# A change to a kernel

A Trainium2 kernel in raw Bass. Each change is traced through the code before it is run; then its result is given, and at the end why.

## The inputs

From the reference program:

~~~python
D_MODEL = 1024
BATCH = 1
SEQ = 128
DEPTH = 2
DEC_BATCH = 1
DEC_SEQ = 256
PAST_LEN = 128
GRID_W = 64
EPS = 1e-6
ATT_HEADS = 8
ATT_KV_HEADS = 2
HEAD_DIM = 64
ATT_GROUP = ATT_HEADS // ATT_KV_HEADS
ATT_W = ATT_HEADS * HEAD_DIM
KV_W = ATT_KV_HEADS * HEAD_DIM
ATT_COLS = ATT_W + 2 * KV_W
WINDOW = 128
BLK = 128
ROPE_BASE = 10000.0
RW_HEADS = 4
RW_HD = 64
RW_W = RW_HEADS * RW_HD
RW_W_RANK = 32
RW_A_RANK = 32
RW_G_RANK = 64
RW_COLS = 3 * RW_W + RW_W_RANK + RW_A_RANK + RW_G_RANK
RW_DECAY_SCALE = 0.606531
RW_GN_EPS = 64e-5
SSD_HEADS = 4
SSD_HD = 64
SSD_W = SSD_HEADS * SSD_HD
SSD_GROUPS = 2
SSD_STATE = 64
SSD_CONV_K = 3
SSD_CONV_DIM = SSD_W + 2 * SSD_GROUPS * SSD_STATE
SSD_CHUNK = 128
SSD_COLS = SSD_W + SSD_CONV_DIM + SSD_HEADS
IN_COLS = ATT_COLS + RW_COLS + SSD_COLS
MIX_W = ATT_W + RW_W + SSD_W
N_EXPERTS = 16
N_GROUPS = 4
EXP_PER_GROUP = N_EXPERTS // N_GROUPS
TOP_K = 2
D_FF = 256
MOE_BLK = 128
kernel_name = 'hybrid_diffusion_prefix_trunk_step'
~~~

The reference program's inputs, by name, type and shape:

~~~text
x_prompt: float32 [1, 128, 1024]
x_sample: float32 [1, 256, 1024]
cache_k: float32 [1, 2, 128, 2, 64]
cache_v: float32 [1, 2, 128, 2, 64]
state_rwkv: float32 [1, 2, 2, 4, 64, 64]
state_ssd: float32 [1, 2, 2, 4, 64, 64]
c: float32 [1, 1024]
c_ctx: float32 [1024]
w_mod: float32 [2, 1024, 6144]
b_mod: float32 [2, 6144]
norm1_w: float32 [2, 1024]
norm2_w: float32 [2, 1024]
w_in: float32 [2, 1024, 2436]
w_out: float32 [2, 1024, 1024]
q_norm_w: float32 [2, 64]
k_norm_w: float32 [2, 64]
attn_sink: float32 [2, 8]
rw_mu: float32 [2, 2, 896]
rw_w0: float32 [2, 2, 256]
rw_w_up: float32 [2, 2, 32, 256]
rw_a0: float32 [2, 2, 256]
rw_a_up: float32 [2, 2, 32, 256]
rw_g_up: float32 [2, 64, 256]
rw_k_k: float32 [2, 256]
rw_k_a: float32 [2, 256]
rw_r_k: float32 [2, 4, 64]
rw_ln_w: float32 [2, 256]
rw_ln_b: float32 [2, 256]
ssd_conv_w: float32 [2, 3, 512]
ssd_conv_b: float32 [2, 512]
ssd_dt_bias: float32 [2, 2, 4]
ssd_a_log: float32 [2, 2, 4]
ssd_d: float32 [2, 4]
ssd_norm_w: float32 [2, 256]
router_w: float32 [1024, 16]
router_bias: float32 [16]
exp_gate: float32 [2, 16, 1024, 256]
exp_up: float32 [2, 16, 1024, 256]
exp_down: float32 [2, 16, 256, 1024]
~~~

## The kernel

This version passes the check below. Parts that the changes do not touch are left out, as marked.

~~~python
import concourse.bass as bass
from concourse import mybir
from contextlib import ExitStack
DEPTH = 2
P = 128
D = 1024
KT = D // P
TILES = 3
COL = [0, P + 1, 2 * P + 1]
W = 3 * P + 1
LAT = COL[1]
SEGMENTS = [(0, 0, P), (1, LAT, W)]
# ... lines 13 to 16 left out
UQ, UK, UV, UR, URK, URV, ULORA, UZ, UX, UB, UC, UDT = 0, 4, 5, 6, 8, 10, 12, 13, 15, 17, 18, 19
U_TILES = 20
U_ORDER = [ULORA, URK, URK + 1, URV, URV + 1, UR, UR + 1] + list(range(UQ, UV + 1)) + list(range(UZ, UDT + 1))
U_PLACE = {c: n for n, c in enumerate(U_ORDER)}
DT_ROWS = 64
# ... lines 22 to 28 left out
ITEM = 2048
GATHERED = 4
MOD_ITEMS, IN_ITEMS, OUT_ITEMS = 24, 10, 4
DENSE_ITEMS = MOD_ITEMS + IN_ITEMS + OUT_ITEMS
# ... lines 33 to 43 stand in the diff
    queue = [(l, c) for l in range(DEPTH) for c in range(MOD_CHUNKS)]
    out = {}
    for l in range(DEPTH):
        for place in MOD_PLACES:
# ... lines 48 to 54 left out
    for at in [(m, x) for m in range(DEPTH) for x in MOD_PLACES]:
# ... lines 56 to 69 left out
RW_STEPS = ["matrices", "power1", "power2", "power3", "power4", "transpose", "cross0", "merge0", "cross1", "merge1"]
CHUNK = 64
CHUNKS = 2 * TILES
# ... lines 73 to 79 left out
def recurrence(q):
    out = [("values", q)]
    if q != 0:
# ... lines 83 to 88 stand in the diff
              4: [("factors", 2), ("factors", 3)] + recurrence(2) + recurrence(3)}
# ... lines 90 to 100 stand in the diff
def key_tiles(t):
    return 3 if t else 1
def columns(names):
    at, out = 0, {}
# ... lines 105 to 108 left out
LAYER_COLS, LAYER_N = columns([
# ... lines 110 to 113 left out
CONST_COLS, CONST_N = columns([
# ... lines 115 to 119 left out
def psum_plan():
    plan = []
    def g(consumer, *key):
        plan.append((key, consumer))
    def fill(l, place):
        for step in modulation_steps(l, place):
            g("a" if step[0] == "mod" else "v", *step)
    for l in range(DEPTH):
# ... lines 128 to 150 left out
        for step, t in ATT_STEPS:
# ... lines 152 to 163 left out
        for step, b in RW_ORDER:
# ... lines 165 to 196 left out
            elif step == "output":
                for d in range(2):
# ... lines 199 to 220 stand in the diff
        for n in range(KT):
            g("v", "out", l, n)
        g("a", "ms", l, 2)
        fill(l, "norm2")
# ... lines 225 to 268 left out
KEPT = 2
# ... lines 270 to 274 left out
    last, number = [None] * len(HOMES), [0] * len(HOMES)
    home, before, count, early = [], [], [], set()
# ... lines 277 to 280 left out
        at = order_of[stream[n][1]]
        lent = [l for l in range(DEPTH) if order_of["sc", l, 0, 0] < at <= order_of["out", l, 3]]
# ... lines 283 to 298 left out
        last[i] = n
# ... lines 300 to 303 left out
        after = []
# ... lines 305 to 316 left out
        first = [n for n in loads if stream[n][0][:2] == ("expert", l) and
                 (HOMES[home[n]][0] in ("sq", "hT") if before[n] is None else stream[before[n]][0][0] == "fixed")]
        at = sorted(loads.index(n) for n in first)
# ... lines 320 to 323 left out
def program(nc, a):
# ... lines 325 to 329 left out
    with ctx:
        def sb(name, n):
            return ctx.enter_context(nc.sbuf_tensor("sb_" + name, [P, n], fp32))
        def sem(name):
            return ctx.enter_context(nc.semaphore(name))
        def shaped(ap, *dims):
            names = [f"d{i}" for i in range(len(dims))]
            sizes = {k: v for k, v in zip(names[1:], dims[1:])}
            return ap.rearrange(f"p ({' '.join(names)}) -> p {' '.join(names)}", **sizes)
        ring = sb("ring", SLOTS * ITEM)
# ... lines 340 to 342 left out
        u_flat = sb("u", U_TILES * (W + 2))[:, :]
        u = shaped(u_flat, U_TILES, W + 2)
        sq_flat = sb("sq", KT * W)[:, :]
        sq = shaped(sq_flat, KT, W)
# ... lines 347 to 355 left out
        tmp = sb("tmp", 2 * W)
        mod_rows = [sb(f"mod_rows{i}", P) for i in range(2)]
        cols = sb("cols", 32)
        AREN = 13776
        arena = sb("arena", AREN)
        state_rw = [shaped(sb(f"state_rw{l}", 256)[:, :], 4, 64) for l in range(DEPTH)]
        state_ssd = [shaped(sb(f"state_ssd{l}", 256)[:, :], 4, 64) for l in range(DEPTH)]
        new_k = [sb(f"new_k{l}", P) for l in range(DEPTH)]
        new_v = [sb(f"new_v{l}", P) for l in range(DEPTH)]
        rows = ctx.enter_context(nc.sbuf_tensor("sb_rows", [P, 2 * TILES], mybir.dt.uint32))
        block_expert = ctx.enter_context(
            nc.sbuf_tensor("sb_block_expert", [P, MORE + 1], mybir.dt.int32))
# ... lines 368 to 376 left out
        def carve(base, *dims):
            n = 1
            for x in dims:
                n *= x
            assert base[1] + n <= base[2], (base, dims)
            ap = base[0][:, base[1]:base[1] + n]
            base[1] += n
            return shaped(ap, *dims) if len(dims) > 1 else ap
        mixed_r = o[:, 6:8, :]
        rw = [arena, 0, AREN]
        kdir = carve(rw, 2, W)
        gate_rw = carve(rw, 2, W)
        bonus = carve(rw, 2, W)
        y_rw = carve(rw, 2, W)
        rv_tm = carve(rw, 2, TILES, P)
        S = [[carve(rw, 4, 64) for _ in range(2)] for _ in range(2)]
# ... lines 393 to 396 left out
        reuse = rw[1]
# ... lines 398 to 406 left out
        lent = [ring, KEPT * ITEM, SLOTS * ITEM]
# ... lines 408 to 411 left out
        tail = [u_flat, 0, 13 * (W + 2)]
        probsT = carve(tail, 3, 8, P)
        tail[1] = tail[2] - 4 * W
        assert tail[1] >= 3 * 8 * P
        conv = carve(tail, 4, W)
        rw2 = [arena, reuse, AREN]
        tail = [u_flat, 0, 13 * (W + 2)]
        spare = [tmp, 0, 2 * W]
# ... lines 420 to 426 stand in the diff
        dt_t = small[:, lora_at:lora_at + W]
# ... lines 428 to 431 left out
        inv = [carve(tail, 4, 64) for _ in range(2)]
        invT = [carve(tail, 4, 64) for _ in RW_BATCHES]
        cross = [carve(spare, 4, 64) for _ in range(2)]
# ... lines 435 to 455 stand in the diff
        w12 = carve(mo, 2, TILES)
# ... lines 457 to 474 left out
        def C(name, rows=slice(0, P)):
            lo, hi = CONST_COLS[name]
            return consts[rows, lo:hi]
        def Lp(name, rows=slice(0, P)):
            lo, hi = LAYER_COLS[name]
            return small[rows, lo:hi]
        def Lc(name, i, rows=slice(0, P)):
            lo = LAYER_COLS[name][0]
            return small[rows, lo + i:lo + i + 1]
        def bc(ap, dim, n):
            ap = ap.unsqueeze(dim)
            shape = list(ap.shape)
            shape[dim] = n
            return ap.broadcast_to(shape)
# ... lines 489 to 497 left out
        psum_filled = sem("psum_filled")
# ... lines 499 to 501 left out
        def open_bank(pe, *key):
            n = index[key]
            assert n == opened[0], (key, plan[opened[0]])
            opened[0] += 1
            if n >= 8:
                old, consumer = plan[n - 8]
                pe.wait_ge(psum_read[consumer], read_no[old])
            return banks[n % 8]
        def filled(eng, *key):
            eng.wait_ge(psum_filled, index[key] + 1)
            return banks[index[key] % 8]
        def read(*key):
            consumer = plan[index[key]][1]
            released[consumer] += 1
            assert read_no[key] == released[consumer], key
            return psum_read[consumer]
        def taken(eng, *key):
            eng.wait_ge(psum_read[plan[index[key]][1]], read_no[key])
# ... lines 520 to 563 left out
        state_ready = sem("state_ready")
# ... lines 565 to 580 stand in the diff
        mix_ready = sem("mix_ready")
# ... lines 582 to 661 left out
        def _(pool):
            pool.wait_ge(zeros_set, 1)
            filled(pool, "u", 0, 3)
            pool.dma_start(x_slots.rearrange("(b p) c -> p b c", p=SLOT),
                           bc(o_flat[0:SLOT, 0:D], 1, BLOCKS)).then_inc(slots_cleared, 16)
            pool.dma_start(y_slots[EXPERTS * SLOT:, :].rearrange("(b p) c -> p b c", p=SLOT),
                           bc(o_flat[0:SLOT, 0:D], 1, BLOCKS - EXPERTS)).then_inc(slots_cleared, 16)
            for l in range(DEPTH):
                pool.wait_ge(kv_copied, 2 * (l + 1))
                pool.dma_start(a["new_k"][l], new_k[l][:, :]).then_inc(out_written, 16)
# ... lines 672 to 678 stand in the diff
                taken(pool, "hm", l, TILES - 1, 1)
# ... lines 680 to 728 left out
        HALVES = (slice(0, 64), slice(64, P))
        @block.tensor
        def _(pe):
# ... lines 732 to 737 left out
            def mm(out, lhsT, rhs, start=True, stop=True):
                return nc.tensor.matmul(out, lhsT, rhs, start=start, stop=stop, skip_group_check=True)
            def tr(out, in_, n=P):
                return nc.tensor.transpose(out, in_, C("ident")[0:n, 0:n])
# ... lines 742 to 754 left out
            def fill(l, place):
                for kind, ml, c in modulation_steps(l, place):
                    bank = open_bank(pe, kind, ml, c)
                    if kind == "mod":
                        if (ml, c) == (0, 0):
                            pe.wait_ge(cond_ready, 1)
                        for i in range(2):
                            item = shaped(next_item(), 4, 512)
                            for k in range(4):
                                for j in range(4):
                                    last = mm(bank[32 * j:32 * j + 32, 0:P], scond[:, 4 * i + k, :],
                                              item[:, k, j * P:(j + 1) * P], i + k == 0, i * k == 3)
                    else:
                        if (ml, c) == (0, 0):
                            pe.wait_ge(consts_loaded, 16)
                        taken(pe, "mod", ml, c)
                        last = tr(bank[:, 0:P], mod_rows[c % 2][:, 0:P])
                    last.then_inc(psum_filled, 1)
# ... lines 773 to 887 left out
            def eight(bank, at, lhsT, rhs):
                for j in range(4):
                    for q in HALVES:
# ... lines 891 to 900 stand in the diff
                pw, pwT = power[s][:, 0, :, :], power[s][:, 1, :, :]
                if step == "matrices":
# ... lines 903 to 905 left out
                    for i in range(2):
                        for k in range(2):
                            for c, q in enumerate(HALVES):
                                c0 = COL[t] + CHUNK * c
# ... lines 910 to 965 left out
            def recurrence_step(l, step, q):
# ... lines 967 to 1031 left out
                elif step == "output":
# ... lines 1033 to 1043 left out
                    if q:
                        bank = open_bank(pe, "yS", l, q)
                        for i in range(2):
                            for d in range(2):
                                for p in HALVES:
                                    at = (2 * d + i) * 64
# ... lines 1050 to 1125 stand in the diff
                for n in range(KT):
# ... lines 1127 to 1130 left out
            def moe(l):
# ... lines 1132 to 1139 left out
                for t in range(TILES):
                    for k in range(2):
# ... lines 1142 to 1145 left out
                        if (t, k) == (0, 0):
                            bank = open_bank(pe, "lgT", l)
                            taken(pe, "lg", l)
                            tr(bank[:, 0:32 * TILES], logits, 32 * TILES).then_inc(psum_filled, 1)
# ... lines 1150 to 1217 left out
                def more(b):
# ... lines 1219 to 1227 left out
                    with pe.Else():
                        first, end = block_groups(l, b)
                        pe.wait_ge(psum_filled, first)
                        for consumer in "av":
                            pe.wait_ge(psum_read[consumer], reads_before(consumer, first))
                        pe.nop().then_inc(psum_filled, end - first)
# ... lines 1234 to 1244 left out
            for l in range(DEPTH):
                fill(l, "start")
                mean_square(l, 1)
                in_projection(l)
# ... lines 1249 to 1256 stand in the diff
            assert opened[0] == len(plan)
        @block.scalar
        def _(act):
            chain = [0]
            def link(ins):
                chain[0] += 1
                ins.then_inc(chain_a, 1)
                act.wait_ge(chain_a, chain[0])
            def f(out, in_, func, **kw):
                return nc.scalar.activation(out, in_, func, **kw)
            def inverse_root(out, n, eps, *key):
                bank = filled(act, *key)
                link(f(out, bank[:, 0:W], ACT.Ln, bias=C(eps), scale=1.0 / n))
                f(out, out, ACT.Exp, scale=-0.5).then_inc(read(*key), 1)
# ... lines 1271 to 1276 left out
            def fill(l, place):
                for kind, ml, c in modulation_steps(l, place):
                    if kind == "modT":
                        continue
                    bank = filled(act, "mod", ml, c)
                    f(mod_rows[c % 2][:, 0:P], bank[:, 0:P], ACT.Copy).then_inc(read("mod", ml, c), 1)
# ... lines 1283 to 1357 left out
            def attention(l):
# ... lines 1359 to 1397 left out
                for step, t in ATT_STEPS:
                    if step == "scores":
# ... lines 1400 to 1404 left out
                        if t == 2:
                            ssd_steps(l)
                            act.wait_ge(conv_ready, l + 1)
                            f(u[:, UX:UDT, 1:W + 1], conv, ACT.Silu).then_inc(silu_ready, 1)
# ... lines 1409 to 1415 left out
            def ssd_steps(l):
# ... lines 1417 to 1419 left out
                link(f(dta[0:DT_ROWS, :], raw, ACT.Abs, bias=b1))
                f(z, raw, ACT.Relu, bias=b1)
                f(neg_a[0:DT_ROWS, 0:1], Lc("alog", 0, slice(0, DT_ROWS)), ACT.Exp)
# ... lines 1423 to 1434 stand in the diff
                    copy(power[s].rearrange("p k j n -> p (k j) n"), "p", l, b, int(step[-1]))
# ... lines 1436 to 1441 left out
                elif step == "values":
# ... lines 1443 to 1467 stand in the diff
                for t in range(TILES):
                    for k in range(2):
                        bank = filled(act, "hm", l, t, k)
                        f(h_tm[:, t, 512 * k:512 * k + 512], bank[:, :], ACT.Copy).then_inc(read("hm", l, t, k), 1)
# ... lines 1472 to 1481 left out
                def copy_tokens(b):
                    bank = filled(act, "xb", l, b)
                    f(xbT[:, b % GATHERED, :, :], shaped(bank[:, :], KT, SLOT), ACT.Copy).then_inc(read("xb", l, b), 1)
# ... lines 1485 to 1512 left out
            for l in range(DEPTH):
# ... lines 1514 to 1521 left out
                both = shaped(tmp[:, :], 2, W)
# ... lines 1523 to 1530 stand in the diff
        def _(dve):
            v = nc.vector
            chain = [0]
            def link(ins):
                chain[0] += 1
                ins.then_inc(chain_v, 1)
                dve.wait_ge(chain_v, chain[0])
            def tt(out, x, y, op):
                return v.tensor_tensor(out, x, y, op)
            def stt(out, x, s, y, op0, op1):
                return v.scalar_tensor_tensor(out, x, s, y, op0, op1)
# ... lines 1542 to 1555 left out
            def fill(l, place):
                for kind, ml, c in modulation_steps(l, place):
                    if kind == "mod":
                        continue
                    bank = filled(dve, "modT", ml, c)
                    out = mod[:, 4 * c:4 * c + 4, :]
                    bm = bc(C(f"bmod{ml}")[:, 4 * c:4 * c + 4], 2, 2)
                    tt(out, shaped(bank[:, 0:P], 4, 32)[:, :, 0:2], bm, ALU.add).then_inc(read("modT", ml, c), 1)
                    for scale, name, last_chunk in ((scale1, "n1", 3), (scale2, "n2", 9)):
                        if c == last_chunk:
                            taken(dve, "modT", ml, c)
                            sc = mod[:, 4 * c - 4:4 * c + 4, :]
                            link(stt(scale, sc, 1.0, bc(C(f"{name}_{ml}"), 2, 2), ALU.add, ALU.mult))
# ... lines 1569 to 1718 left out
            def first_states(l):
# ... lines 1720 to 1728 left out
# ... lines 1729 to 1738 stand in the diff
                def four(bank):
                    return shaped(bank[:, 0:256], 4, 64)
                if step == "matrices":
# ... lines 1742 to 1752 left out
                    tt(inv[s], power[s][:, 0, :, :], bc(C("ident64"), 1, 4), ALU.add).then_inc(matrices_ready, 1)
# ... lines 1754 to 1778 left out
            def recurrence_step(l, step, q):
# ... lines 1780 to 1810 left out
                elif step == "output":
# ... lines 1812 to 1821 left out
                    if q:
                        bank = filled(dve, "yS", l, q)
                        taken(dve, "y", l, q, 1)
                        for d in range(2):
                            c = chunk_of(q, d)
                            c0 = COL[c // 2] + CHUNK * (c % 2)
                            out = y_rw[:, :, c0:c0 + CHUNK]
                            last = tt(out, out, shaped(bank[:, d * P:d * P + P], 2, 64), ALU.add)
                        last.then_inc(read("yS", l, q), 1)
                        taken(dve, "yS", l, q)
            def rwkv_norm(l):
                last = v.memset(y_rw[:, :, P:LAT], 0.0)
                last.then_inc(gn_in_ready, 1)
                dve.wait_ge(gn_in_ready, l + 1)
                for i in range(2):
                    bank = filled(dve, "gnm", l, i)
# ... lines 1838 to 1843 stand in the diff
                    last = ts(y_rw[:, i, :], y_rw[:, i, :], Lc("lnw", i), Lc("lnb", i), ALU.mult, ALU.add)
# ... lines 1845 to 1853 stand in the diff
                    taken(dve, "u", l, U_PLACE[UX + j])
                for j in tiles:
                    last = ts(conv[:, j, :], u[:, UX + j, 1:W + 1], cw[:, 4 + j:5 + j], Lc("cb", j),
# ... lines 1857 to 1865 left out
            def ssd_steps(l):
# ... lines 1867 to 1876 left out
                for t in range(TILES):
                    c0 = COL[t]
# ... lines 1879 to 1959 stand in the diff
                for g, lo, hi in SEGMENTS:
                    last = stt(xT[:, n, lo:hi], bank[:, lo:hi], mod[:, first + n, g:g + 1], xT[:, n, lo:hi],
# ... lines 1962 to 2009 left out
                link(v.tensor_tensor_scan(ends, C("ones")[:, 0:16], nb, 0.0, ALU.mult, ALU.add))
# ... lines 2011 to 2099 left out
            for l in range(DEPTH):
# ... lines 2101 to 2140 left out
                ssd_steps(l)
# ... lines 2142 to 2149 stand in the diff
# ... lines 2150 to 2153 left out
def constants():
    import numpy as np
    i = np.arange(P)
    row, col = i[:, None], i[None, :]
    same = lambda n: (row // n == col // n).astype(np.float32)
# ... lines 2159 to 2240 left out
        def s(name, v, rows=slice(0, P)):
# ... lines 2242 to 2265 left out
        lo = LAYER_COLS["lora"][0]
# ... lines 2267 to 2279 left out
    for name, (lo, hi) in CONST_COLS.items():
# ... lines 2281 to 2294 left out
    rw = r["new_rw"].reshape(DEPTH, 2, 64, 2, 2, 64).transpose(0, 3, 4, 1, 5, 2).reshape(1, DEPTH, 2, 4, 64, 64)
# ... lines 2296 to 2298 left out
~~~

## The check

Each version is built for the chip and then run in the instruction-level simulator with its race detector on. The run must end, and the outputs must be finite and agree with the reference within bounds. A version can fail by a data race, a semaphore race, a deadlock, NaN or inf, wrong values, a read of memory that it has not written, or a refusal by the build. The simulator fills memory that was never written with NaN and refuses most reads of bytes that still belong to an earlier tile. The race detector takes semaphore waits and drains, with what follows from them, as order. Queue order serves between TensorE's matmuls and transposes, except in the row-tile case below; on another engine it does not order a compute instruction's write after an earlier compute instruction's read, whatever the distance. It also counts as data races, when nothing orders them, two engines on one PSUM bank and 32-partition quadrant, reads included; two matmuls from different row tiles of one tiling mode into one bank and quadrant; and two Pool instructions in which different Q7 cores both read or both write the same 16 partitions, the cores being counted from each operand's start partition. A wait on an engine's compute instruction covers its earlier compute instructions. Most reads of SBUF or PSUM bytes last written under another tensor's name are refused, padding included.

## Change 1, to the kernel above

~~~diff
--- before.py
+++ after.py
@@ -33,11 +33,11 @@
 LAYER_ITEMS = DENSE_ITEMS + EXPERTS * EXPERT_ITEMS
 SLOTS = 5
 MOD_CHUNKS = 12
-MOD_PLACES = ["start", "norm1", "sc0", "sc2", "pv1", "pv2", "ssd", "ys", "norm2", "rows", "tail"]
+MOD_PLACES = ["start", "norm1", "sc0", "sc2", "pv1", "pv2", "rw", "ssd", "norm2", "rows", "tail"]
 MOD_AT = {(0, "start"): 2, (0, "norm1"): 2, (0, "sc0"): 1, (0, "sc2"): 1, (0, "pv1"): 1, (0, "pv2"): 1,
-          (0, "ssd"): 1, (0, "ys"): 1, (0, "norm2"): 1, (0, "rows"): 2, (0, "tail"): 1,
-          (1, "start"): 1, (1, "norm1"): 1, (1, "sc0"): 1, (1, "sc2"): 1, (1, "pv1"): 1, (1, "pv2"): 1, (1, "ssd"): 1,
-          (1, "ys"): 1, (1, "norm2"): 1, (1, "rows"): 1}
+          (0, "rw"): 1, (0, "ssd"): 1, (0, "norm2"): 1, (0, "rows"): 2, (0, "tail"): 1,
+          (1, "start"): 1, (1, "norm1"): 1, (1, "sc0"): 1, (1, "sc2"): 1, (1, "pv1"): 1, (1, "pv2"): 1, (1, "rw"): 1,
+          (1, "ssd"): 1, (1, "norm2"): 1, (1, "rows"): 1}
 AFTER_U = {2: ["decay_lora"], 3: ["a_lora", "gate_lora"], 4: ["key_squares"], 6: ["rw_values"], 8: ["bonus"],
            12: ["qk_squares"], 13: ["v_columns"], 15: ["rotation"]}
 def modulation_schedule():
@@ -83,6 +83,19 @@
         out.append(("carry", q))
     out += [("solve", q), ("state", q), ("output", q)]
     return out[:-2] + out[-1:] if q == CHUNKS - 1 else out
+SSD_BESIDE = {
+    (0, "matrices"): [("fill", "rw"), ("ssd_columns", 0), ("ssd_rows", 0)],
+    (0, "power1"): [("ssd_rows", 1), ("ssd_rows", 2)], (0, "power2"): [("ssd_rows", 3), ("ssd_rows", 4)],
+    (0, "power3"): [("ssd_rows", 5), ("ssd_rows", 6)], (0, "power4"): [("ssd_rows", 7), ("ssd_carry", 0)],
+    (0, "transpose"): [("ssd_tokens", 0)], (0, "cross0"): [("ssd_tokens", 1)], (0, "merge0"): [("ssd_tokens", 2)],
+    (0, "cross1"): [("ssd_args", 0)], (0, "merge1"): [("ssd_args", 1)],
+    (2, "matrices"): [("ssd_args", 2)], (2, "power1"): [("ssd_args", 3)],
+    (2, "power2"): [("ssd_decays", 0), ("ssd_args", 4)], (2, "power3"): [("ssd_args", 5)],
+    (2, "power4"): [("ssd_args", 6)], (2, "transpose"): [("ssd_args", 7)], (2, "cross0"): [("ssd_decays", 1)],
+    (2, "merge0"): [("ssd_queries", 0)], (2, "cross1"): [("ssd_queries", 1)], (2, "merge1"): [("ssd_queries", 2)],
+    (4, "matrices"): [("ssd_queries", 3)], (4, "power1"): [("ssd_values", 0)], (4, "power2"): [("ssd_values", 1)],
+    (4, "power3"): [("ssd_values", 2)], (4, "transpose"): [("ssd_scores", 0)], (4, "cross0"): [("ssd_scores", 1)],
+    (4, "merge0"): [("ssd_scores", 2)]}
 def rw_order():
     out = []
     behind = {0: [], 2: [("factors", 0), ("factors", 1)] + recurrence(0) + recurrence(1),
@@ -90,11 +103,12 @@
     for first in (0, 2, 4):
         extra = behind[first]
         for n, step in enumerate(RW_STEPS):
-            out += [(step, first), (step, first + 1)]
+            out += [(step, first), (step, first + 1)] + SSD_BESIDE.get((first, step), [])
             k = -(-len(extra) // (len(RW_STEPS) - n))
             out += extra[:k]
             extra = extra[k:]
-    return out + [("factors", 4), ("factors", 5)] + recurrence(4) + recurrence(5)
+    out += [("ssd_ends", 0), ("factors", 4), ("factors", 5)] + recurrence(4)
+    return out + [("ssd_states", 0)] + recurrence(5)
 RW_ORDER = rw_order()
 SSD_STATES = [(0, 0), (0, 1), (1, 0), (2, 1)]
 ATT_STEPS = [("scores", 0), ("scores", 1), ("values", 0), ("scores", 2), ("values", 1), ("values", 2)]
@@ -199,22 +213,26 @@
                     g("v", "y", l, b, d)
                 if b:
                     g("v", "yS", l, b)
+            elif step == "fill":
+                fill(l, b)
+            elif step == "ssd_columns":
+                g("a", "dtt", l)
+            elif step == "ssd_rows":
+                g("a", "cs", l, b)
+            elif step == "ssd_tokens":
+                g("a", "xt", l, b)
+            elif step == "ssd_scores":
+                g("v", "gt", l, b)
+            elif step == "ssd_states":
+                g("v", "hst", l)
         for i in range(2):
             g("v", "gnm", l, i)
+        for grp in range(2):
+            g("v", "ys", l, 0, grp)
         for i in range(2):
             g("a", "gnv", l, i)
         fill(l, "ssd")
-        g("a", "dtt", l)
-        for r in range(8):
-            g("a", "cs", l, r)
-        for t in range(TILES):
-            g("a", "xt", l, t)
-            for grp in range(2):
-                g("v", "gt", l, t, grp)
-        for s in range(4):
-            g("v", "hst", l, s)
-        fill(l, "ys")
-        for t in range(TILES):
+        for t in range(1, TILES):
             for grp in range(2):
                 g("v", "ys", l, t, grp)
         g("a", "yms", l)
@@ -420,7 +438,7 @@
         g4 = [carve(rw2, 4, 4, 64) for _ in RW_BATCHES]
         at_o = [[o_flat, (4 + 2 * i) * W, (6 + 2 * i) * W] for i in range(2)]
         kb_tm = [carve(at_o[0], 4, P), carve(at_o[1], 4, P), carve(rw2, 4, P), carve(rw2, 4, P)]
-        ssd_end = rw2[1]
+        step_start = lent[1]
         dta = carve(lent, W)
         cs = carve(lent, W)
         lora_at = LAYER_COLS["lora"][0]
@@ -435,21 +453,23 @@
         r_values = [carve(tail, 4, 64) for _ in range(CHUNKS)]
         ar = shaped(hT_flat, 2, 2, 2, W)
         kb = shaped(sq_flat, 2, 2, 2, W)
-        norm_start, norm_end = 2 * W, 8 * W
-        ss = [arena, 0, norm_start]
-        dtc = carve(ss, TILES, 2, DT_ROWS)
-        total_b = carve(ss, 8, TILES)
-        decay_in = carve(ss, TILES, 8)
-        chunk_decay = carve(ss, 8, TILES)
-        h_mid = carve(ss, 4, 64)
-        ss = [arena, norm_start, norm_end]
-        xdt = carve(ss, TILES, 2, 4, 64)
-        y_ssd = carve(ss, 2, W)
-        ss = [arena, norm_end, ssd_end]
+        ss = [ring, KEPT * ITEM, SLOTS * ITEM]
         le = carve(ss, 8, W)
         ce = carve(ss, 8, 2 * P)
+        decay_in = carve(ss, 4, 4)
+        chunk_decay = carve(ss, 2, 4)
+        assert ss[1] <= step_start
+        ss = [arena, rw2[1], AREN]
         x_tm = carve(ss, TILES, 3 * P)
+        h_mid = carve(ss, 4, 64)
+        ss = [u_flat, UDT * (W + 2), U_TILES * (W + 2)]
+        dtc = carve(ss, TILES, 2, DT_ROWS)
+        ss = [arena, reuse, reuse + 2 * 1024]
+        xdt = carve(ss, TILES, 2, 4, 64)
+        ss = [arena, reuse + 2 * 1024, reuse + 6 * 1024]
         xdd = carve(ss, 4, 4, 64)
+        y_ssd = carve(ss, 2, W)
+        ssd_root = carve(ss, W)
         mo = [arena, 0, AREN]
         rt = carve(mo, 24, 48)
         cmp = carve(mo, MORE, EXPERTS)
@@ -565,16 +585,13 @@
         matrices_ready = sem("matrices_ready")
         gn_in_ready = sem("gn_in_ready")
         gn_sq_ready = sem("gn_sq_ready")
-        rwkv_done = sem("rwkv_done")
         conv_ready = sem("conv_ready")
         silu_ready = sem("silu_ready")
         dt_parts = sem("dt_parts")
         cs_ready = sem("cs_ready")
         lat_decay_ready = sem("lat_decay_ready")
         le_arg_ready = sem("le_arg_ready")
-        din_arg_ready = sem("din_arg_ready")
         le_ready = sem("le_ready")
-        din_ready = sem("din_ready")
         xdd_ready = sem("xdd_ready")
         gated_sq_ready = sem("gated_sq_ready")
         z_ready = sem("z_ready")
@@ -672,7 +689,7 @@
                 pool.dma_start(a["new_v"][l], new_v[l][:, :]).then_inc(out_written, 16)
                 taken(pool, "st", l, CONTEXT_STEPS - 1, 1)
                 pool.dma_start(shaped(a["new_rw"][l], 4, 64), state_rw[l]).then_inc(out_written, 16)
-                taken(pool, "hst", l, 1)
+                taken(pool, "hst", l)
                 pool.dma_start(shaped(a["new_ssd"][l], 4, 64), state_ssd[l]).then_inc(out_written, 16)
                 pool.wait_ge(slots_cleared, 32)
                 pool.wait_ge(rows_ready, l + 1)
@@ -891,10 +908,49 @@
                         last = mm(bank[q, at + 64 * j:at + 64 * j + 64], lhsT[q, j, :], rhs[q, j, :])
                 return last
             def rwkv_step(l, step, b):
-                if step in RW_STEPS:
+                if step == "fill":
+                    fill(l, b)
+                elif step in RW_STEPS:
                     inverse_step(l, step, b)
+                elif step[:4] == "ssd_":
+                    ssd_step(l, step, b)
                 else:
                     recurrence_step(l, step, b)
+            def ssd_step(l, step, k):
+                if step == "ssd_columns":
+                    bank = open_bank(pe, "dtt", l)
+                    pe.wait_ge(cs_ready, l + 1)
+                    for t in range(TILES):
+                        for i, src in ((0, dt_t), (1, cs)):
+                            c = (2 * t + i) * DT_ROWS
+                            last = tr(bank[:, c:c + DT_ROWS], src[0:DT_ROWS, COL[t]:COL[t] + P], DT_ROWS)
+                    last.then_inc(psum_filled, 1)
+                elif step == "ssd_rows":
+                    bank = open_bank(pe, "cs", l, k)
+                    row = 32 * (k // 4) + k % 4
+                    pick = C("ident")[0:DT_ROWS, row:row + 1].broadcast_to([DT_ROWS, P])
+                    mm(bank[:, 0:W], pick, cs[0:DT_ROWS, :]).then_inc(psum_filled, 1)
+                elif step == "ssd_tokens":
+                    bank = open_bank(pe, "xt", l, k)
+                    pe.wait_ge(silu_ready, l + 1)
+                    for i in range(3):
+                        last = tr(bank[:, i * P:(i + 1) * P], u[:, UX + i, 1 + COL[k]:1 + COL[k] + P])
+                    last.then_inc(psum_filled, 1)
+                elif step == "ssd_scores":
+                    bank = open_bank(pe, "gt", l, k)
+                    for g, p in enumerate(HALVES):
+                        last = mm(bank[:, g * P:(g + 1) * P], u[p, UB, 1 + COL[k]:1 + COL[k] + P],
+                                  u[p, UC, 1 + COL[k]:1 + COL[k] + P])
+                    last.then_inc(psum_filled, 1)
+                elif step == "ssd_states":
+                    bank = open_bank(pe, "hst", l)
+                    pe.wait_ge(xdd_ready, l + 1)
+                    for i, (t, d) in enumerate(SSD_STATES):
+                        for g in range(2):
+                            p = 64 * g
+                            last = mm(bank[p:p + 64, i * P:(i + 1) * P], x_tm[:, t, 2 * P + p:2 * P + p + 64],
+                                      xdd[:, i, 2 * g:2 * g + 2, :])
+                    last.then_inc(psum_filled, 1)
             def inverse_step(l, step, b):
                 t, d = RW_BATCHES[b]
                 s = b % 2
@@ -1050,76 +1106,45 @@
                                     last = mm(bank[p, at:at + 64], old[p, 2 * d + i, :],
                                               ar[p, d, i, 1, starts[d]:starts[d] + CHUNK])
                         last.then_inc(psum_filled, 1)
-            def rwkv_norm(l):
+            def mixer_ends(l):
                 for i in range(2):
                     bank = open_bank(pe, "gnm", l, i)
                     pe.wait_ge(gn_in_ready, l + 1)
                     mm(bank[:, 0:W], C("head"), y_rw[:, i, :]).then_inc(psum_filled, 1)
+                ssd_output(l, 0)
                 for i in range(2):
                     bank = open_bank(pe, "gnv", l, i)
                     pe.wait_ge(gn_sq_ready, l + 1)
                     mm(bank[:, 0:W], C("head"), sq[:, i, :]).then_inc(psum_filled, 1)
-            def ssd(l):
                 fill(l, "ssd")
-                bank = open_bank(pe, "dtt", l)
-                pe.wait_ge(cs_ready, l + 1)
-                for t in range(TILES):
-                    for k, src in ((0, dt_t), (1, cs)):
-                        c = (2 * t + k) * DT_ROWS
-                        last = tr(bank[:, c:c + DT_ROWS], src[0:DT_ROWS, COL[t]:COL[t] + P], DT_ROWS)
-                last.then_inc(psum_filled, 1)
-                for r in range(8):
-                    bank = open_bank(pe, "cs", l, r)
-                    row = 32 * (r // 4) + r % 4
-                    pick = C("ident")[0:DT_ROWS, row:row + 1].broadcast_to([DT_ROWS, P])
-                    mm(bank[:, 0:W], pick, cs[0:DT_ROWS, :]).then_inc(psum_filled, 1)
-                for t in range(TILES):
-                    bank = open_bank(pe, "xt", l, t)
-                    pe.wait_ge(silu_ready, l + 1)
-                    for i in range(3):
-                        last = tr(bank[:, i * P:(i + 1) * P], u[:, UX + i, 1 + COL[t]:1 + COL[t] + P])
-                    last.then_inc(psum_filled, 1)
-                    for g in range(2):
-                        bank = open_bank(pe, "gt", l, t, g)
-                        p = 64 * g
-                        mm(bank[:, 0:P], u[p:p + 64, UB, 1 + COL[t]:1 + COL[t] + P],
-                           u[p:p + 64, UC, 1 + COL[t]:1 + COL[t] + P]).then_inc(psum_filled, 1)
-                for s, (t, d) in enumerate(SSD_STATES):
-                    bank = open_bank(pe, "hst", l, s)
-                    pe.wait_ge(xdd_ready, l + 1)
-                    for g in range(2):
-                        p = 64 * g
-                        last = mm(bank[p:p + 64, 0:P], x_tm[:, t, 2 * P + p:2 * P + p + 64],
-                                  xdd[:, s, 2 * g:2 * g + 2, :])
-                    last.then_inc(psum_filled, 1)
-                fill(l, "ys")
-                for t in range(TILES):
-                    c0, c1 = COL[t], COL[t] + P
-                    if t == 0:
-                        taken(pe, "gt", l, 2, 1)
-                    if t == 1:
-                        taken(pe, "hst", l, 3)
-                    for g in range(2):
-                        bank = open_bank(pe, "ys", l, t, g)
-                        for hh in range(2):
-                            h, p = 2 * g + hh, 64 * hh
-                            out = bank[p:p + 64, 0:P]
-                            for d in range(2):
-                                r = 4 * d + h
-                                last = mm(out, xdt[:, t, d, h, :], le[:, r, c0:c1], d == 0, d == 1 and t == 0)
-                            if t > 0:
-                                for d in range(2):
-                                    r, q = 4 * d + h, 64 * g
-                                    first = t == 1 + d
-                                    src = shaped(Lp("sssd"), 4, 64) if first else h_mid
-                                    hs = src[q:q + 64, 2 * d + hh, :]
-                                    last = mm(out, hs, ce[q:q + 64, r, (t - 1) * P:t * P], False, d == 1)
-                        last.then_inc(psum_filled, 1)
+                ssd_output(l, 1)
+                ssd_output(l, 2)
                 bank = open_bank(pe, "yms", l)
                 pe.wait_ge(gated_sq_ready, l + 1)
                 for i in range(2):
-                    last = mm(bank[:, 0:W], C("ones"), sq[:, i, :], i == 0, i == 1)
+                    last = mm(bank[:, 0:W], C("ones"), sq[:, 2 + i, :], i == 0, i == 1)
                 last.then_inc(psum_filled, 1)
+            def ssd_output(l, t):
+                c0, c1 = COL[t], COL[t] + P
+                for g in range(2):
+                    bank = open_bank(pe, "ys", l, t, g)
+                    taken(pe, "gt", l, t)
+                    if t:
+                        taken(pe, "hst", l)
+                    for hh in range(2):
+                        h, p = 2 * g + hh, 64 * hh
+                        out = bank[p:p + 64, 0:P]
+                        for d in range(2):
+                            r = 4 * d + h
+                            last = mm(out, xdt[:, t, d, h, :], le[:, r, c0:c1], d == 0, d == 1 and t == 0)
+                        if t > 0:
+                            for d in range(2):
+                                r, q = 4 * d + h, 64 * g
+                                first = t == 1 + d
+                                src = shaped(Lp("sssd"), 4, 64) if first else h_mid
+                                hs = src[q:q + 64, 2 * d + hh, :]
+                                last = mm(out, hs, ce[q:q + 64, r, (t - 1) * P:t * P], False, d == 1)
+                    last.then_inc(psum_filled, 1)
             def out_projection(l):
                 taken(pe, "pv", l, 2)
                 pe.wait_ge(mix_ready, l + 1)
@@ -1249,8 +1274,7 @@
                 attention(l)
                 for step, b in RW_ORDER:
                     rwkv_step(l, step, b)
-                rwkv_norm(l)
-                ssd(l)
+                mixer_ends(l)
                 out_projection(l)
                 mean_square(l, 2)
                 moe(l)
@@ -1423,12 +1447,32 @@
                 link(f(dta[0:DT_ROWS, :], dta[0:DT_ROWS, :], ACT.Exp, scale=-1.0))
                 f(dta[0:DT_ROWS, :], dta[0:DT_ROWS, :], ACT.Ln, bias=1.0).then_inc(dt_parts, 1)
             def rwkv_step(l, step, b):
+                if step == "fill":
+                    fill(l, b)
+                    return
                 s = b % 2
                 def copy(out, *key):
                     bank = filled(act, *key)
                     n = out.shape[1] * out.shape[2]
                     f(out, shaped(bank[:, 0:n], out.shape[1], out.shape[2]), ACT.Copy).then_inc(read(*key), 1)
-                if step == "power3":
+                if step == "ssd_columns":
+                    bank = filled(act, "dtt", l)
+                    f(dtc, bank[:, 0:6 * DT_ROWS].rearrange("p (t k r) -> p t k r", t=TILES, k=2), ACT.Copy)\
+                        .then_inc(read("dtt", l), 1)
+                elif step == "ssd_rows":
+                    bank = filled(act, "cs", l, b)
+                    f(le[:, b, :], bank[:, 0:W], ACT.Copy).then_inc(read("cs", l, b), 1)
+                elif step == "ssd_carry":
+                    taken(act, "cs", l, 7)
+                    f(ce, le[:, :, LAT:W], ACT.Exp).then_inc(lat_decay_ready, 1)
+                elif step == "ssd_tokens":
+                    bank = filled(act, "xt", l, b)
+                    f(x_tm[:, b, :], bank[:, 0:3 * P], ACT.Copy).then_inc(read("xt", l, b), 1)
+                elif step == "ssd_decays":
+                    act.wait_ge(le_arg_ready, 8 * l + 4 * (b + 1))
+                    part = le[:, 4 * b:4 * b + 4, :]
+                    f(part, part, ACT.Exp).then_inc(le_ready, 1)
+                elif step == "power3":
                     bank = filled(act, "p", l, b, 3)
                     f(power[s][:, 1, :, :], shaped(bank[:, 256:512], 4, 64), ACT.Copy).then_inc(read("p", l, b, 3), 1)
                 elif step in ("power1", "power2"):
@@ -1443,25 +1487,6 @@
                     copy(r_values[b], "rv", l, b)
                 elif step == "solve":
                     copy(x_sol, "x", l, b)
-            def ssd(l):
-                taken(act, "yS", l, CHUNKS - 1)
-                bank = filled(act, "dtt", l)
-                f(dtc, bank[:, 0:6 * DT_ROWS].rearrange("p (t k r) -> p t k r", t=TILES, k=2), ACT.Copy)\
-                    .then_inc(read("dtt", l), 1)
-                for r in range(8):
-                    bank = filled(act, "cs", l, r)
-                    f(le[:, r, :], bank[:, 0:W], ACT.Copy).then_inc(read("cs", l, r), 1)
-                taken(act, "cs", l, 7)
-                f(ce, le[:, :, LAT:W], ACT.Exp).then_inc(lat_decay_ready, 1)
-                for t in range(TILES):
-                    bank = filled(act, "xt", l, t)
-                    f(x_tm[:, t, :], bank[:, 0:3 * P], ACT.Copy).then_inc(read("xt", l, t), 1)
-                act.wait_ge(din_arg_ready, l + 1)
-                f(decay_in, decay_in, ACT.Exp)
-                f(chunk_decay, total_b, ACT.Exp).then_inc(din_ready, 1)
-                act.wait_ge(le_arg_ready, l + 1)
-                f(le, le, ACT.Exp).then_inc(le_ready, 1)
-                fill(l, "ys")
             def moe(l):
                 bank = filled(act, "lg", l)
                 f(logits, bank[0:32 * TILES, 0:P], ACT.Copy).then_inc(read("lg", l), 1)
@@ -1523,8 +1548,7 @@
                 logarithms(both, 64, "eps_gn", [("gnv", l, i) for i in range(2)])
                 f(both, both, ACT.Exp, scale=-0.5).then_inc(gn_root_ready, 1)
                 fill(l, "ssd")
-                ssd(l)
-                inverse_root(tmp[:, 0:W], 256, "eps", "yms", l)
+                inverse_root(ssd_root, 256, "eps", "yms", l)
                 squares(l, 2)
                 moe(l)
         @block.vector
@@ -1729,10 +1753,71 @@
                 v.tensor_copy(decay_step[:, 0:2, 1], decay_half[:, 0:2, 1])
                 link(v.tensor_copy(decay_step[:, 2:4, 0], decay_half[:, 2:4, 0]))
             def rwkv_step(l, step, b):
-                if step in RW_STEPS:
+                if step == "fill":
+                    fill(l, b)
+                elif step in RW_STEPS:
                     inverse_step(l, step, b)
+                elif step[:4] == "ssd_":
+                    ssd_step(l, step, b)
                 else:
                     recurrence_step(l, step, b)
+            def ssd_step(l, step, k):
+                if step == "ssd_args":
+                    d, row = k // 4, 32 * (k // 4) + k % 4
+                    dve.wait_ge(lat_decay_ready, l + 1)
+                    taken(dve, "dtt", l)
+                    for t in range(TILES):
+                        part = le[:, k, COL[t]:COL[t] + P]
+                        last = stt(part, part, dtc[:, t, 1, row:row + 1], C(f"ssd{d}"), ALU.subtract, ALU.add)
+                    last.then_inc(le_arg_ready, 1)
+                elif step == "ssd_queries":
+                    if k == 0:
+                        dve.wait_ge(lat_decay_ready, l + 1)
+                        dve.wait_ge(silu_ready, l + 1)
+                        for i, (t, d) in enumerate(SSD_STATES[2:]):
+                            e = (t - 1) * P + (P - 1 if d == 0 else 0)
+                            last = v.tensor_copy(chunk_decay[:, i, :], ce[:, 4 * d:4 * d + 4, e])
+                        link(last)
+                    g, d = divmod(k, 2)
+                    q, r = HALVES[g], 4 * d + 2 * g
+                    tt(ce[q, r:r + 2, :], ce[q, r:r + 2, :], bc(u[q, UC, 1 + LAT:1 + W], 1, 2), ALU.mult)
+                elif step == "ssd_values":
+                    taken(dve, "xt", l, k)
+                    xv = x_tm[:, k, 0:2 * P].rearrange("p (h c) -> p h c", h=4)
+                    for d in range(2):
+                        tt(xdt[:, k, d, :, :], xv, bc(dtc[:, k, 0, 32 * d:32 * d + 4], 2, 64), ALU.mult)
+                elif step == "ssd_scores":
+                    if k == 0:
+                        dve.wait_ge(le_ready, 2 * (l + 1))
+                        for i, (t, d) in enumerate(SSD_STATES):
+                            e = COL[t] + (P - 1 if d == 0 else 0)
+                            last = v.tensor_copy(decay_in[:, i, :], le[:, 4 * d:4 * d + 4, e])
+                        link(last)
+                    bank = filled(dve, "gt", l, k)
+                    for g in range(2):
+                        for r in (2 * g, 4 + 2 * g):
+                            x = le[:, r:r + 2, COL[k]:COL[k] + P]
+                            last = tt(x, x, bc(bank[:, g * P:(g + 1) * P], 1, 2), ALU.mult)
+                    last.then_inc(read("gt", l, k), 1)
+                elif step == "ssd_ends":
+                    taken(dve, "gt", l, TILES - 1)
+                    for i, (t, d) in enumerate(SSD_STATES):
+                        last = tt(xdd[:, i, :, :], xdt[:, t, d, :, :], bc(decay_in[:, i, :], 2, 64), ALU.mult)
+                    last.then_inc(xdd_ready, 1)
+                elif step == "ssd_states":
+                    init = shaped(Lp("sssd"), 4, 64)
+                    bank = filled(dve, "hst", l)
+                    for i, (t, d) in enumerate(SSD_STATES):
+                        src = shaped(bank[:, i * P:(i + 1) * P], 2, 64)
+                        if t == 0:
+                            v.tensor_copy(state_ssd[l][:, 2 * d:2 * d + 2, :], src)
+                        else:
+                            for g, q in enumerate(HALVES):
+                                for hh in range(2):
+                                    last = stt(h_mid[q, 2 * d + hh, :], init[q, 2 * d + hh, :],
+                                               chunk_decay[q, i - 2, 2 * g + hh:2 * g + hh + 1], src[q, hh, :],
+                                               ALU.mult, ALU.add)
+                    last.then_inc(read("hst", l), 1)
             def inverse_step(l, step, b):
                 d = RW_BATCHES[b][1]
                 s = b % 2
@@ -1838,6 +1923,7 @@
                     stt(y_rw[:, i, :], bank[:, 0:W], -1.0 / 64, y_rw[:, i, :], ALU.mult, ALU.add).then_inc(read("gnm", l, i), 1)
                 taken(dve, "gnm", l, 1)
                 tt(sq[:, 0:2, :], y_rw, y_rw, ALU.mult).then_inc(gn_sq_ready, 1)
+            def rwkv_output(l):
                 dve.wait_ge(gn_root_ready, l + 1)
                 link(tt(y_rw, y_rw, shaped(tmp[:, :], 2, W), ALU.mult))
                 for i in range(2):
@@ -1845,9 +1931,7 @@
                 link(last)
                 link(tt(y_rw, y_rw, bonus, ALU.add))
                 for lo, hi in ((0, P), (LAT, W)):
-                    last = tt(o[:, 4:6, lo:hi], y_rw[:, :, lo:hi], gate_rw[:, :, lo:hi], ALU.mult)
-                last.then_inc(rwkv_done, 1)
-                dve.wait_ge(rwkv_done, l + 1)
+                    tt(o[:, 4:6, lo:hi], y_rw[:, :, lo:hi], gate_rw[:, :, lo:hi], ALU.mult)
             def ssd_convolution(l, *tiles):
                 cw = Lp("cw")
                 for j in tiles:
@@ -1879,81 +1963,22 @@
                     last = stt(cs[B, c0:c0 + P], dta[B, c0:c0 + P], cols[B, 16 + t:17 + t], cs[B, c0:c0 + P],
                                ALU.add, ALU.subtract)
                 last.then_inc(cs_ready, 1)
-            def ssd(l):
-                dve.wait_ge(rwkv_done, l + 1)
-                taken(dve, "cs", l, 7)
-                taken(dve, "dtt", l)
-                for t in range(TILES):
-                    for d in range(2):
-                        e = COL[t] + (P - 1 if d == 0 else 0)
-                        last = v.tensor_copy(total_b[:, 4 * d:4 * d + 4, t:t + 1], le[:, 4 * d:4 * d + 4, e:e + 1])
-                link(last)
-                for t in range(TILES):
-                    for d in range(2):
-                        last = tt(decay_in[:, t, 4 * d:4 * d + 4], total_b[:, 4 * d:4 * d + 4, t],
-                                  dtc[:, t, 1, 32 * d:32 * d + 4], ALU.subtract)
-                last.then_inc(din_arg_ready, 1)
-                dve.wait_ge(lat_decay_ready, l + 1)
-                for r in range(8):
-                    d, row = r // 4, 32 * (r // 4) + r % 4
-                    for t in range(TILES):
-                        last = stt(le[:, r, COL[t]:COL[t] + P], le[:, r, COL[t]:COL[t] + P],
-                                   dtc[:, t, 1, row:row + 1], C(f"ssd{d}"), ALU.subtract, ALU.add)
-                last.then_inc(le_arg_ready, 1)
-                taken(dve, "xt", l, 2)
-                for t in range(TILES):
-                    xv = x_tm[:, t, 0:2 * P].rearrange("p (h c) -> p h c", h=4)
-                    for d in range(2):
-                        last = tt(xdt[:, t, d, :, :], xv, bc(dtc[:, t, 0, 32 * d:32 * d + 4], 2, 64), ALU.mult)
-                link(last)
-                dve.wait_ge(din_ready, l + 1)
-                for s, (t, d) in enumerate(SSD_STATES):
-                    last = tt(xdd[:, s, :, :], xdt[:, t, d, :, :], bc(decay_in[:, t, 4 * d:4 * d + 4], 2, 64),
-                              ALU.mult)
-                last.then_inc(xdd_ready, 1)
-                dve.wait_ge(silu_ready, l + 1)
-                for g in range(2):
-                    q = slice(64 * g, 64 * g + 64)
-                    for d in range(2):
-                        r = 4 * d + 2 * g
-                        last = tt(ce[q, r:r + 2, :], ce[q, r:r + 2, :], bc(u[q, UC, 1 + LAT:1 + W], 1, 2), ALU.mult)
-                dve.wait_ge(le_ready, l + 1)
-                for t in range(TILES):
-                    for g in range(2):
-                        bank = filled(dve, "gt", l, t, g)
-                        for r in (2 * g, 4 + 2 * g):
-                            x = le[:, r:r + 2, COL[t]:COL[t] + P]
-                            last = tt(x, x, bc(bank[:, 0:P], 1, 2), ALU.mult)
-                        last.then_inc(read("gt", l, t, g), 1)
-                init = shaped(Lp("sssd"), 4, 64)
-                for s, (t, d) in enumerate(SSD_STATES):
-                    bank = filled(dve, "hst", l, s)
-                    src = shaped(bank[:, 0:P], 2, 64)
-                    if t == 0:
-                        last = v.tensor_copy(state_ssd[l][:, 2 * d:2 * d + 2, :], src)
-                    else:
-                        for g in range(2):
-                            q = slice(64 * g, 64 * g + 64)
-                            for hh in range(2):
-                                r = 4 * d + 2 * g + hh
-                                last = stt(h_mid[q, 2 * d + hh, :], init[q, 2 * d + hh, :],
-                                           chunk_decay[q, r, t:t + 1], src[q, hh, :], ALU.mult, ALU.add)
-                    last.then_inc(read("hst", l, s), 1)
-                fill(l, "ys")
-                for t in range(TILES):
-                    for i in range(2):
-                        bank = filled(dve, "ys", l, t, i)
-                        last = stt(y_ssd[:, i, COL[t]:COL[t] + P], u[:, UX + i, 1 + COL[t]:1 + COL[t] + P],
-                                   Lc("dskip", i), bank[:, 0:P], ALU.mult, ALU.add)
-                        last.then_inc(read("ys", l, t, i), 1)
+            def ssd_output(l, t):
+                for i in range(2):
+                    bank = filled(dve, "ys", l, t, i)
+                    stt(y_ssd[:, i, COL[t]:COL[t] + P], u[:, UX + i, 1 + COL[t]:1 + COL[t] + P],
+                        Lc("dskip", i), bank[:, 0:P], ALU.mult, ALU.add).then_inc(read("ys", l, t, i), 1)
+            def ssd_gate(l):
+                taken(dve, "ys", l, TILES - 1, 1)
                 link(v.memset(y_ssd[:, :, P:LAT], 0.0))
                 dve.wait_ge(z_ready, l + 1)
                 link(tt(y_ssd, y_ssd, u[:, UZ:UZ + 2, 1:W + 1], ALU.mult))
-                tt(sq[:, 0:2, :], y_ssd, y_ssd, ALU.mult).then_inc(gated_sq_ready, 1)
+                tt(sq[:, 2:4, :], y_ssd, y_ssd, ALU.mult).then_inc(gated_sq_ready, 1)
+            def ssd_norm(l):
                 taken(dve, "yms", l)
                 for i in range(2):
                     for lo, hi in ((0, P), (LAT, W)):
-                        last = stt(o[:, 6 + i, lo:hi], y_ssd[:, i, lo:hi], Lc("nw", i), tmp[:, lo:hi],
+                        last = stt(o[:, 6 + i, lo:hi], y_ssd[:, i, lo:hi], Lc("nw", i), ssd_root[:, lo:hi],
                                    ALU.mult, ALU.mult)
                 last.then_inc(mix_ready, 1)
             def add_gated(bank, n, first):
@@ -2142,8 +2167,13 @@
                 for step, b in RW_ORDER:
                     rwkv_step(l, step, b)
                 rwkv_norm(l)
+                ssd_output(l, 0)
                 fill(l, "ssd")
-                ssd(l)
+                ssd_output(l, 1)
+                ssd_output(l, 2)
+                ssd_gate(l)
+                rwkv_output(l)
+                ssd_norm(l)
                 for n in range(KT):
                     bank = filled(dve, "out", l, n)
                     add_gated(bank, n, 16).then_inc(read("out", l, n), 1)
~~~

### Trace

1. The hunks in order.
 - MOD_PLACES/MOD_AT: "ys" goes, "rw" enters before "ssd".
 - SSD_BESIDE and `rw_order`: SSD steps are placed between inverse steps; `ssd_ends` and `ssd_states` come late.
 - `psum_plan`: new keys. "gt" loses its group index, "hst" its state index, and "ys" of tile 0 moves before "gnv".
 - Buffers: `le`, `ce`, `decay_in`, `chunk_decay` move to the lent ring; `x_tm`, `h_mid` after `rw2`; `dtc` into u tile UDT; `xdt`, `xdd`, `y_ssd`, `ssd_root` onto the start of `rw2`.
 - Semaphores: `rwkv_done`, `din_arg_ready`, `din_ready` go.
 - Pool: waits on `taken(pool, "hst", l)`.
 - PE: `ssd_step`, `mixer_ends`, `ssd_output`.
 - ACT: SSD branches in `rwkv_step`; `ssd` removed.
 - DVE: `ssd_step`, `rwkv_output`, `ssd_output`, `ssd_gate`, `ssd_norm`.

2. Modulation order. Fills now run norm1 … pv2, rw, ssd, norm2. The plan's `fill(l, b)` runs at RW_ORDER's ("fill", "rw"), and PE, ACT and DVE all meet that entry in the same list. One chunk moves from "ys" to "rw" for each layer, so the totals per layer stay the same. Closed.

3. PSUM order against the consumers. After the recurrence the plan has v: gnm 0, 1, ys 0 (two), the fill's modT, ys 1 and 2 (four); a: gnv 0, 1, mod, yms. DVE runs `rwkv_norm`, `ssd_output(l, 0)`, `fill`, `ssd_output` 1 and 2. ACT runs the logarithms, `fill`, `inverse_root`. PE's `mixer_ends` opens in the plan's order. `read`'s assert holds for these keys.

4. Ring overlay. `ss` starts at 2·2048 = 4096; le 8·385 = 3080, ce 8·256 = 2048, decay_in 16, chunk_decay 8, so it ends at 9248. The two carves after `step_start` take 770 and must end by 10240, so `step_start` must lie in 9248..9470. The lent carves are left out (408 to 411), so the total cannot be formed. For earlier attention reads, ACT's first write of `le` follows `filled(act, "cs", l, 0)`, behind all PE's earlier work. PE by then has waited on `cs_ready` and the rw fill's modT path.

5. Arena. g4 is the first carve of `rw2`, 1024 each: g4[0] and g4[1] lie under `xdt` (1536 of 2048); `xdd` covers g4[2], `y_ssd` sits at 3072..3842, `ssd_root` at 3842..4227, against a limit of 6144. `x_tm` 1152 and `h_mid` 256 follow `rw2[1]`; unseen carves prevent a total against 13776. Does xdt overwrite a live g4? `ssd_values` 0 is at (4, "power1"); recurrence 0 and 1 are spent during first = 2, and DVE's later bank waits on PE cover PE's earlier reads. `xdd` is written at `ssd_ends`, after recurrence 3, whose output DVE waited for with `filled(dve, "yS", l, q)`. That closes it, taking batches 0,1 / 2,3 / 4,5 to belong to recurrence steps 0,1 / 2,3 / 4,5, as `behind` indicates.

6. `dtc` in tile 19: 384 of 387 words, outside `tail`'s 13 tiles. ACT's earlier reads of the raw dt lead to `dt_parts`, DVE's `cs_ready`, PE's transposes and ACT's `filled(act, "dtt", l)`. The write is ordered behind them.

7. `le` and decays. `ssd_args` k waits `lat_decay_ready`, which ACT raises after `taken(act, "cs", l, 7)`; eight increments per layer. `ssd_decays` 0 waits 8l+4, after args 3 in the list; `ssd_decays` 1 waits 8l+8, after args 7 at (2, "transpose"). `ssd_scores` 0 waits `le_ready` ≥ 2(l+1). For l = 0 the values are 4, 8 and 2; for l = 1 they are 12, 16 and 4. No cycle. chunk_decay reads `ce` at e = 127 for (1, 0) and e = 128 for (2, 1), which are the last column of tile 1 and the first of tile 2; the `link` closes the in-place multiply behind those reads.

8. The merged "hst" bank. For each state, g = 0 and 1 write `bank[p:p+64, i*P:(i+1)*P]` from `x_tm[:, t, …]`, with all 128 contraction rows. The outputs are in partitions 0-63 and 64-127, so they differ in column tile, and the row tile is the whole array. Four states by 128 columns fill 512 fp32, exactly one bank. Each group is a single matmul, so a later start flag clearing bits does no harm. Closed.

9. The merged "gt" bank. The new lines are `for g, p in enumerate(HALVES): last = mm(bank[:, g * P:(g + 1) * P], u[p, UB, …], u[p, UC, …])`. Trip g = 0: operands on partitions 0-63, so row tile 0 of height 64; output partitions 0-127, columns 0-127. Trip g = 1: operands on partitions 64-127, so row tile 64; output partitions 0-127, columns 128-255 of the same bank. Both have K = 64 and M = 128, hence one tiling mode with two row tiles. Is anything between them? There is no wait in the loop; only `last` increments `psum_filled`, and `open_bank` runs once, before both. Does queue order serve? The check excepts row tiles. The Trainium skill's PSUM page says that different row tiles may not access one bank at the same time, that software must keep them apart, and that on silicon two such writes of one tiling mode raise a collision in a shared bank and quadrant. The columns being disjoint therefore does not close it.

10. Comparison with the removed code: it opened `open_bank(pe, "gt", l, t, g)` inside the g loop, so the two row tiles went to two banks. The printed `eight` and yS code writes `bank[p, …]` from the same half p, so its row tiles fall in different quadrants. The ys bank for group g uses only half q = 64·g beside full-height matmuls, so no two 64-row tiles meet there. The new gt loop is the place where two row tiles share all four quadrants of one bank. It occurs for k = 0, 1, 2 in both layers, on every schedule.

11. Remaining places. `y_ssd` columns P:LAT are memset before the product, behind `taken(dve, "ys", l, TILES - 1, 1)`. `sq[:, 2:4]` overlays kb, whose PE reads precede the gnm fill. `rwkv_output` writes o 4:6 and `ssd_norm` raises `mix_ready` later on the same engine, so the wait covers both.

12. Forecast. The semaphore values and consumer order work out, and the unseen space totals carry asserts but show no sign of overflow. The certain fault is the pair of matmuls in `ssd_scores`, row tiles 0 and 64 into one bank with nothing between; the race detector should report it at the first gt bank.

Verdict before the run: it fails with a data race (chance of passing: 7 in 100).

### Result

The version failed with a data race.

~~~text
PsumBankConflict: PSUM bank conflict (core 0): PE WRITE(bank2) and the earlier PE WRITE(bank2) both use PSUM bank 2, partitions 0-31, and nothing orders them: the earlier instruction is PE instruction #1575 and engine PE is only synchronized with PE instructions through #1534. PSUM collision: two Tensor Engine matmuls from different row tiles (stationary operands at SBUF partitions 0 and 64, tiling mode 64x128) write the same PSUM bank quadrant (partitions 0-127 and 0-127) without ordering. The PE array runs different row tiles of one tiling mode concurrently; on trn2 this is NRT error 1004 (PSUM_COLLISION) at 4 or more fp32 columns per matmul and silently wrong sums at 1-2 columns.
Prior Instruction I-3978 :  PE Matmult wait:S[psum_read_by_vector]>=112 out=[dt.float32@bank2_set:[[512, 128], [1, 128]]] in=[dt.float32@sb_u_set+6967:[[7740, 64], [1, 128]], dt.float32@sb_u_set+6580:[[7740, 64], [1, 128]]] start_tensor_calc=True stop_tensor_calc=True tile_size=(64, 128) tile_position=(0, 0) 
Current Instruction I-3979 :  PE Matmult out=[dt.float32@bank2_set+128:[[512, 128], [1, 128]]] in=[dt.float32@sb_u_set+502327:[[7740, 64], [1, 128]], dt.float32@sb_u_set+501940:[[7740, 64], [1, 128]]] start_tensor_calc=True stop_tensor_calc=True tile_size=(64, 128) tile_position=(64, 0)  update:S[psum_filled]++1
~~~

## Trying a fix

Step 9 found it. I-3978 is trip g = 0 of `ssd_scores` (tile_position (0, 0)), I-3979 trip g = 1 ((64, 0), offset +128), both in bank 2. The earlier one is PE #1575, while PE is synchronized only through #1534. A completion wait between the trips is needed.

~~~diff
--- before.py
+++ after.py
@@ -594,4 +594,5 @@
         le_ready = sem("le_ready")
         xdd_ready = sem("xdd_ready")
+        gt_half = sem("gt_half")
         gated_sq_ready = sem("gated_sq_ready")
         z_ready = sem("z_ready")
@@ -942,4 +943,7 @@
                         last = mm(bank[:, g * P:(g + 1) * P], u[p, UB, 1 + COL[k]:1 + COL[k] + P],
                                   u[p, UC, 1 + COL[k]:1 + COL[k] + P])
+                        if g == 0:
+                            last.then_inc(gt_half, 1)
+                            pe.wait_ge(gt_half, TILES * l + k + 1)
                     last.then_inc(psum_filled, 1)
                 elif step == "ssd_states":
~~~

The second matmul now starts only after the first completes, and the merged bank stays. Counts run 1 to 3 in layer 0 and 4 to 6 in layer 1; each increment follows the previous wait. The plan and `psum_filled` are unchanged, and the change removed three semaphores, so one more fits. The wait depends on an already issued matmul, so no cycle arises. The risk is a later fault in the moved buffers or left-out load waits. Chance of passing: 82 in 100.

The patched version passed the check.

The run confirms that a completion wait between the two trips clears the report; `gt_half` and its wait were tested together, and the patched version was not run on a chip. The patch cures the fault and keeps the merged bank. The wait is one cure and not the only one that the rule allows: a bank for each row tile, as before the change, would also keep the two writes apart. It gives up the overlap of the two row tiles and holds PE's later instructions behind the first matmul, six times in all. The printed `ssd_output` and `ssd_states` show no second place to mend.

## Why change 1 failed

The check, the message and the Trainium skill's PSUM page decide it: different row tiles of one tiling mode may not write one bank and quadrant at the same time, and PE queue order does not separate them. Before the change, `open_bank(pe, "gt", l, t, g)` inside the g loop gave each row tile its own bank.

On a chip this would do harm: the skill page gives error 1004 at four or more fp32 columns, and each matmul here has 128. Not run on a chip.

The trace in hindsight. The forecast was right. Step 9 decided it, by setting the single `open_bank` beside two K = 64 matmuls with 128-partition outputs. Step 10 showed that the removed code used two banks, and step 12's claim for the first gt bank agrees with the printed offsets, which are those of k = 0. Steps 4 and 5 rest partly on left-out carves, and step 6 on the left-out lines that bind `raw`. The patched version keeps the same overlays, the PSUM plan and the wait values of step 7, so its pass settles the doubts over ring and arena space and over those values for the simulator. No second fault showed once the first was gone.

To carry over. When a change merges several matmul outputs into one PSUM bank, check the start partition and height of each stationary operand: different row tiles of one tiling mode writing the same quadrants need separate banks, or a wait or an explicit drain between them, even at disjoint columns.
